# Tail of the last layer: final post-norm of the second token tile, its sum of squares, and the output stores

A Trainium2 kernel in raw Bass, reviewed for correctness before it was run.

## The reference

~~~python
import math
import jax, jax.numpy as jnp
from jax import lax
import numpy as np
D_MODEL = 1024
BATCH = 1
SEQ = 256
DEPTH = 2
N_HEADS = 8
QK_NOPE_DIM = 64
QK_ROPE_DIM = 32
V_HEAD_DIM = 64
Q_LORA_RANK = 384
KV_LORA_RANK = 256
ROPE_THETA = 10000.0
Q_BLOCK = 128
CONV_CHANNELS = 512
CONV_WIDTH = 31
POOL_WINDOWS = (2, 4, 8, 16)
POOL_GROUPS = 4
POOL_CHANNELS = 512
POOL_GROUP_DIM = POOL_CHANNELS // POOL_GROUPS
N_BRANCHES = 3
D_FF = -(-8 * D_MODEL // (3 * 256)) * 256
EPS = 1e-6
IN_WIDTHS = (Q_LORA_RANK, KV_LORA_RANK, QK_ROPE_DIM, 2 * CONV_CHANNELS, POOL_CHANNELS, N_BRANCHES * D_MODEL)
D_IN = sum(IN_WIDTHS)
kernel_name = "hybrid_mla_conformer_pool_gated_block"
def rms_norm(x, g):
    x32 = x.astype(jnp.float32)
    y = x32 * lax.rsqrt(jnp.mean(x32 * x32, axis=-1, keepdims=True) + EPS)
    return (y * g.astype(jnp.float32)).astype(x.dtype)
def layer_norm(x, g, b):
    x32 = x.astype(jnp.float32)
    mu = jnp.mean(x32, axis=-1, keepdims=True)
    xc = x32 - mu
    y = xc * lax.rsqrt(jnp.mean(xc * xc, axis=-1, keepdims=True) + EPS)
    return (y * g.astype(jnp.float32) + b.astype(jnp.float32)).astype(x.dtype)
def rope_tables(positions):
    inv_freq = ROPE_THETA ** (-jnp.arange(0, QK_ROPE_DIM, 2, dtype=jnp.float32) / QK_ROPE_DIM)
    ang = positions.astype(jnp.float32)[..., None] * inv_freq
    return jnp.cos(ang), jnp.sin(ang)
def apply_rope(x, cos, sin):
    x32 = x.astype(jnp.float32)
    half = x32.shape[-1] // 2
    x1, x2 = x32[..., :half], x32[..., half:]
    out = jnp.concatenate([x1 * cos - x2 * sin, x2 * cos + x1 * sin], axis=-1)
    return out.astype(x.dtype)
def mla_branch(c_q, c_kv, k_rope_raw, cos, sin, q_norm, w_uq, kv_norm, w_uk, w_uv, w_o):
    B, S, _ = c_q.shape
    q = (rms_norm(c_q, q_norm) @ w_uq).reshape(B, S, N_HEADS, QK_NOPE_DIM + QK_ROPE_DIM)
    q_nope = q[..., :QK_NOPE_DIM]
    q_rope = apply_rope(q[..., QK_NOPE_DIM:], cos[:, :, None, :], sin[:, :, None, :])
    c_kv_n = rms_norm(c_kv, kv_norm)
    k_nope = (c_kv_n @ w_uk).reshape(B, S, N_HEADS, QK_NOPE_DIM)
    v = (c_kv_n @ w_uv).reshape(B, S, N_HEADS, V_HEAD_DIM)
    k_rope = apply_rope(k_rope_raw, cos, sin)
    nb = S // Q_BLOCK
    qn_blocks = q_nope.reshape(B, nb, Q_BLOCK, N_HEADS, QK_NOPE_DIM).transpose(1, 0, 2, 3, 4)
    qr_blocks = q_rope.reshape(B, nb, Q_BLOCK, N_HEADS, QK_ROPE_DIM).transpose(1, 0, 2, 3, 4)
    starts = jnp.arange(nb, dtype=jnp.int32) * Q_BLOCK
    key_idx = jnp.arange(S, dtype=jnp.int32)
    scale = 1.0 / math.sqrt(QK_NOPE_DIM + QK_ROPE_DIM)
    def attend(args):
        qn, qr, start = args
        s = jnp.einsum('bqhd,bkhd->bhqk', qn, k_nope) + jnp.einsum('bqhr,bkr->bhqk', qr, k_rope)
        s = s.astype(jnp.float32) * scale
        q_idx = start + jnp.arange(Q_BLOCK, dtype=jnp.int32)
        causal = key_idx[None, :] <= q_idx[:, None]
        s = jnp.where(causal[None, None], s, -jnp.inf)
        p = jax.nn.softmax(s, axis=-1).astype(v.dtype)
        return jnp.einsum('bhqk,bkhd->bqhd', p, v)
    o = lax.map(attend, (qn_blocks, qr_blocks, starts))
    o = o.transpose(1, 0, 2, 3, 4).reshape(B, S, N_HEADS * V_HEAD_DIM)
    return o @ w_o
def conv_branch(u, conv_w, conv_b, ln_g, ln_b, w_out):
    a, g = jnp.split(u, 2, axis=-1)
    h = a * jax.nn.sigmoid(g)
    h = lax.conv_general_dilated(h, conv_w[:, None, :], window_strides=(1,),
                                 padding=[(CONV_WIDTH - 1, 0)],
                                 dimension_numbers=('NWC', 'WIO', 'NWC'),
                                 feature_group_count=CONV_CHANNELS) + conv_b
    h = jax.nn.silu(layer_norm(h, ln_g, ln_b))
    return h @ w_out
def pool_branch(u, pool_w, pool_scale, w_out):
    B, S, _ = u.shape
    u32 = u.astype(jnp.float32).reshape(B, S, POOL_GROUPS, POOL_GROUP_DIM)
    cs = jnp.cumsum(u32, axis=1)
    t = jnp.arange(S, dtype=jnp.int32)
    outs = []
    for gi, w in enumerate(POOL_WINDOWS):
        c = cs[:, :, gi]
        lag = jnp.pad(c, ((0, 0), (w, 0), (0, 0)))[:, :S]
        count = jnp.minimum(t + 1, w).astype(jnp.float32)[None, :, None]
        outs.append((c - lag) / count)
    pooled = jnp.stack(outs, axis=2)
    d = (pooled - u32).astype(u.dtype)
    m = jnp.einsum('bsgc,gcd->bsgd', d, pool_w).reshape(B, S, POOL_CHANNELS) * pool_scale
    return m @ w_out
def mixer_sublayer(x, cos, sin, norm_pre, w_in, q_norm, w_uq, kv_norm, w_uk, w_uv, w_attn_o,
                   conv_w, conv_b, conv_ln_g, conv_ln_b, w_conv_o, pool_w, pool_scale, w_pool_o,
                   w_mix_o, norm_post):
    B, S, D = x.shape
    h = rms_norm(x, norm_pre)
    z = h @ w_in
    split_at = [int(v) for v in np.cumsum(IN_WIDTHS)[:-1]]
    c_q, c_kv, k_r, u_conv, u_pool, gate_logits = jnp.split(z, split_at, axis=-1)
    y_attn = mla_branch(c_q, c_kv, k_r, cos, sin, q_norm, w_uq, kv_norm, w_uk, w_uv, w_attn_o)
    y_conv = conv_branch(u_conv, conv_w, conv_b, conv_ln_g, conv_ln_b, w_conv_o)
    y_pool = pool_branch(u_pool, pool_w, pool_scale, w_pool_o)
    gates = jax.nn.sigmoid(gate_logits.astype(jnp.float32)).astype(x.dtype).reshape(B, S, N_BRANCHES, D)
    merged = gates[:, :, 0] * y_attn + gates[:, :, 1] * y_conv + gates[:, :, 2] * y_pool
    return rms_norm(merged @ w_mix_o, norm_post)
def ffn_sublayer(x, norm_pre, w_gate, w_up, w_down, norm_post):
    h = rms_norm(x, norm_pre)
    y = (jax.nn.silu(h @ w_gate) * (h @ w_up)) @ w_down
    return rms_norm(y, norm_post)
def setup_inputs(seed: int = 0) -> dict:
    key = jax.random.key(seed)
    ks = jax.random.split(key, 32)
    L, D = DEPTH, D_MODEL
    def dense(k, shape, fan_in):
        return jax.random.normal(k, shape, jnp.float32) * fan_in ** -0.5
    def gain(k, shape):
        return 1.0 + 0.02 * jax.random.normal(k, shape, jnp.float32)
    x = jax.random.normal(ks[0], (BATCH, SEQ, D), jnp.float32)
    offsets = jax.random.randint(ks[1], (BATCH, 1), 0, 4096, dtype=jnp.int32)
    positions = offsets + jnp.arange(SEQ, dtype=jnp.int32)[None, :]
    return {
        "x": x,
        "positions": positions,
        "mix_norm_pre": gain(ks[2], (L, D)),
        "w_in": dense(ks[3], (L, D, D_IN), D),
        "q_norm": gain(ks[4], (L, Q_LORA_RANK)),
        "w_uq": dense(ks[5], (L, Q_LORA_RANK, N_HEADS * (QK_NOPE_DIM + QK_ROPE_DIM)), Q_LORA_RANK),
        "kv_norm": gain(ks[6], (L, KV_LORA_RANK)),
        "w_uk": dense(ks[7], (L, KV_LORA_RANK, N_HEADS * QK_NOPE_DIM), KV_LORA_RANK),
        "w_uv": dense(ks[8], (L, KV_LORA_RANK, N_HEADS * V_HEAD_DIM), KV_LORA_RANK),
        "w_attn_o": dense(ks[9], (L, N_HEADS * V_HEAD_DIM, D), N_HEADS * V_HEAD_DIM),
        "conv_w": dense(ks[10], (L, CONV_WIDTH, CONV_CHANNELS), CONV_WIDTH),
        "conv_b": 0.02 * jax.random.normal(ks[11], (L, CONV_CHANNELS), jnp.float32),
        "conv_ln_g": gain(ks[12], (L, CONV_CHANNELS)),
        "conv_ln_b": 0.02 * jax.random.normal(ks[13], (L, CONV_CHANNELS), jnp.float32),
        "w_conv_o": dense(ks[14], (L, CONV_CHANNELS, D), CONV_CHANNELS),
        "pool_w": dense(ks[15], (L, POOL_GROUPS, POOL_GROUP_DIM, POOL_GROUP_DIM), POOL_GROUP_DIM),
        "pool_scale": 1.0 + 0.1 * jax.random.normal(ks[16], (L, POOL_CHANNELS), jnp.float32),
        "w_pool_o": dense(ks[17], (L, POOL_CHANNELS, D), POOL_CHANNELS),
        "w_mix_o": dense(ks[18], (L, D, D), D),
        "mix_norm_post": gain(ks[19], (L, D)),
        "ffn_norm_pre": gain(ks[20], (L, D)),
        "w_gate": dense(ks[21], (L, D, D_FF), D),
        "w_up": dense(ks[22], (L, D, D_FF), D),
        "w_down": dense(ks[23], (L, D_FF, D), D_FF),
        "ffn_norm_post": gain(ks[24], (L, D)),
    }
def reference(x, positions, mix_norm_pre, w_in, q_norm, w_uq, kv_norm, w_uk, w_uv, w_attn_o,
              conv_w, conv_b, conv_ln_g, conv_ln_b, w_conv_o, pool_w, pool_scale, w_pool_o,
              w_mix_o, mix_norm_post, ffn_norm_pre, w_gate, w_up, w_down, ffn_norm_post):
    cos, sin = rope_tables(positions)
    h = x
    for l in range(DEPTH):
        h = h + mixer_sublayer(h, cos, sin, mix_norm_pre[l], w_in[l], q_norm[l], w_uq[l], kv_norm[l],
                               w_uk[l], w_uv[l], w_attn_o[l], conv_w[l], conv_b[l], conv_ln_g[l],
                               conv_ln_b[l], w_conv_o[l], pool_w[l], pool_scale[l], w_pool_o[l],
                               w_mix_o[l], mix_norm_post[l])
        h = h + ffn_sublayer(h, ffn_norm_pre[l], w_gate[l], w_up[l], w_down[l], ffn_norm_post[l])
    return h
_drawn_inputs = setup_inputs
def setup_inputs(seed=0):
    import zlib
    import numpy as np
    out = dict(_drawn_inputs(seed))
    spreads = {}
    factors = {'q_norm': 8.0,
     'kv_norm': 8.0,
     'conv_ln_g': 12.088,
     'conv_ln_b': 21.094,
     'ffn_norm_post': 3.576,
     'pool_scale': 3.719}
    for name, (base, spread) in spreads.items():
        noise = np.random.default_rng([zlib.crc32(name.encode()), seed]).standard_normal(out[name].shape)
        drawn = base * np.exp(spread * noise) if base else spread * noise
        out[name] = __import__('jax').numpy.asarray(drawn.astype(out[name].dtype))
    for name, factor in factors.items():
        out[name] = (out[name] * factor).astype(out[name].dtype)
    return out
~~~

## The kernel before

This version passed the check below.

Parts that the change does not touch are left out, as marked.

~~~python
from contextlib import ExitStack
import concourse.bass as bass
import numpy as np
from concourse import mybir
F32 = mybir.dt.float32
F32R = mybir.dt.float32r
I32 = mybir.dt.int32
ALU = mybir.AluOpType
ACT = mybir.ActivationFunctionType
AX_X = mybir.AxisListType.X
P = 128
LAYERS, SEQ, D = 2, 256, 1024
TOK = SEQ // P
KD = D // P
HEADS, NOPE, ROPE, VDIM = 8, 64, 32, 64
QK = NOPE + ROPE
HR = ROPE // 2
Q_RANK, KV_RANK = 384, 256
CONV, TAPS = 512, 31
CT = CONV // P
POOL_WINDOWS = (2, 4, 8, 16)
D_FF = 2816
FT = D_FF // P
EPS = 1e-6
MASKED = -2.0 ** 127
LARGEST = 3.4028234e38
TWO_PI = 6.283185307179586
PI_BELOW = 3.1415925
ROUND = 12582912.0
TURN = (6.28125, 0.0019350051879882812, 3.01991598196e-07)
WU = 1024
RING = 5
(U_G, U_A, U_CQ, U_CKV, U_Q, U_POOL, U_K, U_V, U_GATE, U_POOLO, U_ATTNO, U_CONVO, U_MIX, U_FFN,
 U_LAST, U_DOWN, UNITS) = (0, 4, 8, 12, 16, 19, 23, 24, 25, 49, 53, 57, 61, 69, 109, 113, 135)
CKV_W = KV_RANK + ROPE
FULL_CHUNKS = 5
LAST_W = D_FF - 512 * FULL_CHUNKS
CHUNKS = FULL_CHUNKS + 1
BLK = 32
QUADS = P // BLK
HEAD_MOVES = QUADS * (QK // BLK)
POOL_LO = {(l, u) for l in range(LAYERS) for u in (U_FFN, U_FFN + 1)}
# ... lines 43 to 45 left out
WHOLE = 2
HALVED = 2
# ... lines 48 to 51 left out
FIRST_ORDER = ("X0", "X2", "X1", "X3")
PAIR = (("G", "CQ", "Q", "K", "GATE0", "GATE2", "GATE4", "POOLO", "ATTNO", "CONVO", "MIX",
# ... lines 54 to 56 left out
WIDE = ("MIX", "DOWN")
WARM = 6
LAST_UNIT = (
# ... lines 60 to 63 left out
FULL = (len(PAIR[0]), len(PAIR[1]) - len(WIDE))
FREED = tuple(len(uses) - len(WIDE) for uses in PAIR)
# ... lines 66 to 71 left out
TP = (["X0", "X1", "X2", "X3", "HC0", "HC1", "CQ0", "CQ1",
       "MT0", "MT1", "V0", "V1", "M0", "M1", "M2", "M3", "F0", "F1", "F2", "F3"])
TPN = {name: n for n, name in enumerate(TP)}
T_USES = len(TP)
HI_OF = [n for n in TP if n[:2] != "HC"]
MUL_OF = [n for n in TP if n[0] in "XF"]
TP_FULL = T_USES // 2
TP_GIVEN = 2
M_Q, M_D, M_STAT = 0, 1, 2
M_USES = 3
R_X, R_CQ, R_CKV, R_MIX, R_F, R_DOWN, NSTAT = 0, 2, 4, 6, 8, 10, 12
STAT_WIDTH = [D, D, Q_RANK, Q_RANK, KV_RANK, KV_RANK, D, D, D, D, D, D]
C_PRE, C_PREF, C_QN, C_KVN, C_PS, C_CB, C_LG, C_LB, C_CW, NPAR = 0, 8, 16, 19, 21, 25, 29, 33, 37, 161
K_ID, K_FREQ, K_ONE, K_MASK, K_BAND, NCONST = 0, 128, 144, 272, 528, 2064
BANDW = SEQ + P
H_CQ, H_CKV, H_O, H_POOL, H_CONV = 0, 3, 5, 9, 13
STEPS = HEADS // 2 * TOK
TAP_ORDER = [(c, k) for k in range(TAPS) for c in range(CT)]
GATES = 24
# ... lines 91 to 95 left out
P_OUT = tuple(U_GATE + 4 * hp + 15 for hp in range(HEADS // 2))
MT_AFTER = 2
# ... lines 98 to 106 left out
def build(nc, W, pool_w, par_d, const_d, gain_d, x_d, xc_d, pos_d, out_d):
    with ExitStack() as ctx:
        def sb(name, shape, dt=F32):
            return ctx.enter_context(nc.sbuf_tensor(name, shape, dt))
        def sem(name):
            return ctx.enter_context(nc.semaphore(name))
# ... lines 113 to 129 left out
        qk = sb("qk", [P, 2, TOK, HEADS * QK])
        v_sb = sb("v_sb", [P, TOK, HEADS * VDIM])
        diag = sb("diag", [P, SEQ])
        cos2 = sb("cos2", [P, TOK, ROPE])
        sin2 = sb("sin2", [P, TOK, ROPE])
        ang = sb("ang", [P, 6, TOK, HR])
        pos_i = sb("pos_i", [P, TOK], I32)
        pos_f = sb("pos_f", [P, TOK])
        ssq = sb("ssq", [P, LAYERS * NSTAT])
        mean2 = sb("mean2", [P, LAYERS * NSTAT])
        rstd_all = sb("rstd", [P, LAYERS * NSTAT])
        cvar = sb("cvar", [P, TOK])
        crstd = sb("crstd", [P, TOK])
        half = sb("half", [P, 1])
        minus = sb("minus", [P, 1])
        rhalf = sb("rhalf", [P, LAYERS * TOK])
        nmx = sb("nmx", [P, 2, 2])
        rsum = sb("rsum", [P, 2, 2])
        rinv = sb("rinv", [P, 2, 2])
        end_sq = sb("end_sq", [P, 2])
        q_sb, k_sb = qk[:, 0], qk[:, 1]
        qk_flat = qk[:, :, :, :].rearrange("p a t n -> p (a t n)")
        turned_p = qk_flat[:, 768:1536]
        pT = [qk_flat[:, 1536 + 768 * b:1536 + 768 * (b + 1)] for b in range(2)] + [
            buf[:, H_CONV + CT:H_CONV + CT + 3, :].bitcast(F32).rearrange("p k n -> p (k n)") for buf in (hT_hi, hT_lo)]
        junk = qk_flat[:, 0:D]
        pooled = sg[:, :, :].rearrange("p t n -> p (t n)").rearrange("p (g n) -> p g n", g=4)
        u_sb, hc = u_hc[:, 0], u_hc[:, 1]
        q_t = gates[:, :, 2 * D:3 * D].rearrange("p t (h s) -> p t h s", h=HEADS)
        k_t = u_hc[:, :, :, :].rearrange("p b c (t h j) -> p (b c) t h j", t=TOK, h=HEADS)
        turned_q = [gates[:, i // 2, 512 * (i % 2):512 * (i % 2 + 1)] for i in range(QK // BLK)]
        turned_k = [gates[:, 0, D:D + 512], gates[:, 1, D:D + 512], gates[:, 0, D + 512:2 * D]]
        placed_q = [qk_flat[:, 512 * i:512 * (i + 1)] for i in range(QUADS - 1)] + [gates[:, 1, 512:1024]]
        turned_r, placed_r = u_sb[:, 0, :], u_sb[:, 1, :]
        rope_a, rope_b = hc[:, 0, :], hc[:, 1, :]
        xc = hc[:, :, :].rearrange("p t n -> p (t n)").rearrange("p (c n) -> p c n", c=CT)
        sq = sg[:, :, :].rearrange("p t n -> p (t n)").rearrange("p (c n) -> p c n", c=CT)
        hid = u_sb
        x_cols = gates[:, :, 2 * D - KD:3 * D]
        turned, placed = (gates[:, i, 0:D].rearrange("p (q t k j) -> p q t k j", q=QUADS, t=TOK, k=4)
                          for i in range(2))
        cq = gates[:, :, D:D + Q_RANK + CKV_W]
        csum, cprod = (u_sb[:, i, :].rearrange("p (a n) -> p a n", a=2) for i in range(2))
        ident = const[:, K_ID:K_ID + P]
        ones = const[:, K_ONE:K_ONE + P]
        mask = const[:, K_MASK:K_MASK + SEQ]
        acc = ctx.enter_context(nc.psum_tensor("acc", [P, 4, 512], F32))
        tp = ctx.enter_context(nc.psum_tensor("tp", [P, 2, 512], F32))
        misc = ctx.enter_context(nc.psum_tensor("misc", [P, 2, 512], F32))
        raw_in = [sem(f"raw_in{s}") for s in range(RING)]
        first_in = [sem(f"first_in{h}") for h in range(2)]
        halves_in = [sem(f"halves_in{h}") for h in range(2)]
        halved_hi = sem("halved_hi")
        halved_lo = sem("halved_lo")
        first_scaled = sem("first_scaled")
        hi_done = sem("hi_done")
        lo_done = sem("lo_done")
        pool_lo = sem("pool_lo")
# ... lines 188 to 208 left out
        x_ready = [sem(f"x_ready{t}") for t in range(TOK)]
        ssq_done = sem("ssq_done")
        r_done = sem("r_done")
        mean_done = sem("mean_done")
        gain_in = sem("gain_in")
        pw_in = sem("pw_in")
        yg_done = sem("yg_done")
        half_full = sem("half_full")
        last_silu = sem("last_silu")
        turn_done = sem("turn_done")
        place_in = sem("place_in")
        hid_hi = sem("hid_hi")
        hid_lo = sem("hid_lo")
        half_sq = sem("half_sq")
        half_mean = sem("half_mean")
        pad_zero = sem("pad_zero")
        rope_step = sem("rope_step")
        q_roped = sem("q_roped")
        k_roped = sem("k_roped")
        k_nope = sem("k_nope")
        r_turned = sem("r_turned")
        r_out = sem("r_out")
        r_in = sem("r_in")
        r_hi = sem("r_hi")
        r_lo = sem("r_lo")
        q_turned = sem("q_turned")
        k_turned = sem("k_turned")
        q_in = sem("q_in")
        q_stored = sem("q_stored")
        k_in = [sem(f"k_in{i}") for i in range(2)]
        conv_dve = sem("conv_dve")
# ... lines 240 to 257 left out
        p_in = [sem(f"p_in{b}") for b in range(2)]
        summed = sem("summed")
        merged = sem("merged")
        stored = sem("stored")
        between_p = [nc.dram_tensor(f"between_p{n}", (QUADS, P, 6 * BLK), F32, kind="Internal").ap() for n in range(2)]
        between_r = nc.dram_tensor("between_r", (QUADS, P, TOK * KV_RANK // QUADS), F32, kind="Internal").ap()
        block = ctx.enter_context(nc.Block())
        def tokens(t):
            return slice(t * P, (t + 1) * P)
        def shared(n):
            return qk_flat[:, 0:2 * P] if n % 2 == 0 else qk_flat[:, 2 * P:6 * P]
        def probs(n, i):
            return shared(n).rearrange("p (k i n) -> p i k n", i=2, n=P)[:, i]
        def p_blocks(buf):
            return buf.rearrange("p (q a i j) -> p q a i j", q=QUADS, a=3, i=2)
        def split3(ap, a):
            return ap.rearrange("p (a b) -> p a b", a=a)
        def f(ap):
            return ap.bitcast(F32)
        def lo_ready(eng, g):
            eng.wait_ge(pool_lo if on_pool(g) else lo_done, lo_count(g))
        def acc_full(eng, l, b, use):
            pair, t = b // 2, b % 2
            if use in WIDE:
                pair, t = 0, b // 2
            if t == 0:
                eng.wait_ge(full[pair], l * FULL[pair] + fulls(pair, use))
            else:
                eng.wait_ge(unit_used, l * UNITS + LAST_UNIT[pair][use] + 1)
        def acc_freed(eng, l, b, use):
            eng.wait_ge(free[b], l * FREED[b // 2] + freed(b // 2, use) + 1)
        def tp_filled(eng, l, n):
            eng.wait_ge(tp_full[n % 2], l * TP_FULL + n // 2 + 1 - TP_GIVEN)
        def tp_emptied(eng, l, n):
            eng.wait_ge(tp_free[n % 2], l * (T_USES // 2) + n // 2 + 1)
        def hid_tiles(j):
            return slice(4 * j, min(4 * j + 4, FT))
# ... lines 295 to 297 left out
        def hid_part(dst, j, t):
            return dst[:, hid_tiles(j), tokens(t)].rearrange("p k (q j) -> p k q j", q=QUADS)
        def move_keys(eng, l, part):
            for h in range(2):
                eng.wait_ge(misc_full[h], l * 2 + 1)
            for i in range(HEAD_MOVES // 2 * part, HEAD_MOVES // 2 * (part + 1)):
                c, q = divmod(i, QUADS)
                eng.wait_ge(k_turned, l * (QK // BLK) + c + 1)
                eng.dma_start(u_hc[BLK * c:BLK * (c + 1), q // 2, q % 2, :], turned_k[c][BLK * q:BLK * (q + 1), :]
                              ).then_inc(k_in[part], 16)
# ... lines 308 to 311 left out
        def r_part(dst, t):
            return dst[:, H_CKV:H_CKV + KV_RANK // P, tokens(t)].rearrange("p k (q j) -> p k q j", q=QUADS)
        def hi_stored(eng, l, n):
            given = l == 0 and TP[n] in FIRST_ORDER
            eng.wait_ge(tp_hi, l * len(HI_OF) + (FIRST_ORDER if given else HI_OF).index(TP[n]) + 1)
        def misc_emptied(eng, l, b, use):
            eng.wait_ge(misc_free[b], l * M_USES + use + 1)
        def stat_ready(eng, l, n):
            eng.wait_ge(r_done, l * NSTAT + n + 1)
        def given_x(name):
            t, h = divmod(int(name[1:]), 2)
            return x_cols[:, t, KD + 512 * h:KD + 512 * (h + 1)]
        def rstd(l, n):
            return rstd_all[:, l * NSTAT + n:l * NSTAT + n + 1]
        @block.sync
        def _(sp):
            def load_columns(t, piece):
                edges = (0 if t == 0 else KD, KD + 2 * P, KD + 4 * P, KD + D)
                c = slice(edges[piece], edges[piece + 1])
                sp.dma_start(x_cols[:, t, c], xc_d[t * P:(t + 1) * P, c]).then_inc(xc_in[t][piece], 16)
            for piece in range(2):
                for t in range(TOK):
                    load_columns(t, piece)
            def load(l, u, width):
                g = l * UNITS + u
                if RING <= g < RING + WHOLE:
                    sp.wait_ge(unit_used, g - RING + 1)
                elif g >= RING:
                    lo_ready(sp, g - RING)
                if g == HALVED:
                    for h in range(2):
                        c = slice(512 * h, 512 * (h + 1))
                        sp.dma_start(raw[:, g, c], W[g * P:(g + 1) * P, c]).then_inc(halves_in[h], 16)
                    return
                sp.dma_start(raw[:, g % RING, 0:width], W[g * P:(g + 1) * P, 0:width]
                             ).then_inc(raw_in[g % RING], 16)
            def load_gain(l, n):
                if l or n:
                    sp.wait_ge(yg_done, l * 8 + n * 4)
                sp.dma_start(gain[:, :], gain_d[l * 2 + n:l * 2 + n + 1, :].to_broadcast((P, D))
                             ).then_inc(gain_in, 16)
            def load_pool_weights(l):
                if l:
                    tp_filled(sp, l - 1, TPN["MT1"])
                sp.dma_start(pw_sb[:, :], pool_w[l * P:(l + 1) * P, :]).then_inc(pw_in, 16)
            def place(l, j, q):
                sp.wait_ge(turn_done, TOK * (l * CHUNKS + j + 1))
                if l or j:
                    sp.wait_ge(hid_lo, TOK * (l * CHUNKS + j))
                width = (hid_tiles(j).stop - 4 * j) * BLK
                for c in range(QUADS):
                    src, dst = (gates[BLK * at:BLK * (at + 1), i, D // QUADS * to:D // QUADS * (to + 1)]
                                .rearrange("p (t n) -> p t n", t=TOK)[:, :, 0:width]
                                for i, at, to in ((0, q, c), (1, c, q)))
                    sp.dma_start(dst, src).then_inc(place_in, 16)
            def blocks_out(between, turned, ready, count, out):
                sp.wait_ge(ready, count)
                sp.dma_start(between.rearrange("q p m -> p q m"),
                             turned.rearrange("p (q m) -> p q m", q=QUADS)).then_inc(out, 16)
            def blocks_in(between, placed, out, count, landed):
                sp.wait_ge(out, 16 * count)
                for q in range(QUADS):
                    sp.dma_start(placed[BLK * q:BLK * (q + 1), :].rearrange("f (a m) -> f a m", a=QUADS),
                                 between[q].rearrange("(a f) m -> f a m", a=QUADS)).then_inc(landed, 16)
            for l in range(LAYERS):
                for u in range(0 if l else 1, UNITS):
# ... lines 378 to 385 left out
                    if l == 0 and u == U_G + 4:
                        for t in range(TOK):
                            sp.dma_start(x[:, t, :], x_d[t * P:(t + 1) * P, :]).then_inc(x_in[t], 16)
                    if u == U_POOL:
                        load_pool_weights(l)
                    if u == U_GATE + 5:
                        move_keys(sp, l, 1)
                    if u == U_K:
                        blocks_out(between_r, turned_r, r_turned, TOK * (l + 1), r_out)
                    if u == U_GATE:
                        blocks_in(between_r, placed_r, r_out, l + 1, r_in)
                    for hp, after in enumerate(P_OUT):
                        if u == after:
                            if 2 * l + hp // 2:
                                sp.wait_ge(p_in[hp % 2], 16 * QUADS * (2 * l + hp // 2))
                            blocks_out(between_p[hp % 2], turned_p, p_turned, l * STEPS + 2 * hp + 2, p_out)
                        if u == after + 1:
                            blocks_in(between_p[hp % 2], pT[hp], p_out, l * HEADS // 2 + hp + 1, p_in[hp % 2])
                    if u == U_CQ:
                        load_gain(l, 0)
                    if u == U_FFN + 12:
                        load_gain(l, 1)
            for t in range(TOK):
                for h in range(2):
                    sp.wait_ge(x_ready[t], 4 * (LAYERS - 1) + 3 + h)
                    k = slice(512 * h, 512 * (h + 1))
                    sp.dma_start(out_d[t * P:(t + 1) * P, k], x[:, t, k]).then_inc(stored, 16)
            sp.wait_ge(stored, 16 * 2 * TOK)
        @block.tensor
        def _(pe):
            def mm3(out, a_hi, a_lo, b_hi, b_lo, start, stop):
                pe.matmul(out, a_hi, b_hi, start=start, stop=False)
                pe.matmul(out, a_hi, b_lo, start=False, stop=False)
                return pe.matmul(out, a_lo, b_hi, start=False, stop=stop)
            XT, HT = (xT_hi, xT_lo), (hT_hi, hT_lo)
            def tok_mm(g, t, kts, width, banks, srcT, first, last):
                s_hi, s_lo = srcT
                s = g % RING
                for i, kt in enumerate(kts):
                    for j, b in enumerate(banks):
                        c = (i * len(banks) + j) * width
                        mm = mm3(b, s_hi[:, kt, tokens(t)], s_lo[:, kt, tokens(t)],
                                 w_hi[:, s, c:c + width], w_lo[:, s, c:c + width], kt == first, kt == last)
# ... lines 429 to 432 left out
            for l in range(LAYERS):
# ... lines 434 to 436 left out
                def bank_free(b, use):
# ... lines 438 to 440 left out
                    if last in WIDE:
                        pe.wait_ge(x_ready[b // 2], (l if i else l - 1) * 4 + 2 * WIDE.index(last) + b % 2 + 1)
                    elif last:
                        pe.wait_ge(free[b], l * FREED[pair] + freed(pair, use))
# ... lines 445 to 476 left out
                def x_transposes(l, name, t):
                    for h in range(2):
                        pe.wait_ge(x_ready[t], l * 4 + (h + 1 if name == "F" else h - 1))
                        n = l * T_USES + TPN[f"{name}{2 * t + h}"]
                        b = n % 2
# ... lines 482 to 775 left out
        def _(act):
# ... lines 777 to 780 left out
            for l in range(LAYERS):
# ... lines 782 to 882 left out
                for t in range(TOK):
                    bank(2 + t, "CKV")
                    act.activation(cq[:, t, Q_RANK:Q_RANK + CKV_W], acc[:, 2 + t, 0:CKV_W], ACT.Copy,
                                   scale=rstd(l, R_X + t)).then_inc(free[2 + t], 1)
                his(20, 22)
                for t in range(TOK):
# ... lines 889 to 897 left out
                his(22, 23)
                act.wait_ge(ssq_done, l * NSTAT + R_MIX)
                for half_ in range(2):
                    for t in range(TOK):
                        bank(t, "Q")
                        src, done = ((acc, free), (misc, misc_free))[half_]
                        act.activation(q_sb[:, t, 384 * half_:384 * (half_ + 1)], src[:, t, 0:384], ACT.Copy,
                                       scale=stat(R_CQ + t)).then_inc(done[t], 1)
                act.wait_ge(r_in, 16 * QUADS * (l + 1))
                for t in range(TOK):
                    act.activation(r_part(hT_hi, t), r_placed(t), ACT.Copy).then_inc(r_hi, 1)
                his(23, 26)
                act.wait_ge(r_lo, TOK * (l + 1))
                for t in range(TOK):
                    bank(2 + t, "POOL")
                    act.activation(u_sb[:, t, :], acc[:, 2 + t, :], ACT.Copy,
                                   scale=rstd(l, R_X + t)).then_inc(free[2 + t], 1)
                def store_q(q):
                    act.wait_ge(q_in, 16 * HEAD_MOVES * (l + 1))
                    src = placed_q[q][0:QK, :].rearrange("p (t h j) -> p t h j", t=TOK, h=HEADS)
                    act.activation(q_t[0:QK, :, :, q * BLK:(q + 1) * BLK], src, ACT.Copy).then_inc(q_stored, 1)
                his(26, 27)
                for t in range(TOK):
                    bank(t, "K")
                    act.activation(k_sb[:, t, :].rearrange("p (h d) -> p h d", h=HEADS)[:, :, 0:NOPE],
                                   acc[:, t, :].rearrange("p (h d) -> p h d", h=HEADS), ACT.Copy,
                                   scale=stat(R_CKV + t)).then_inc(k_nope, 1)
                    act.wait_ge(k_nope, l * TOK + (t + 1))
                    act.sem_inc(free[t], 1)
                for h in range(2):
                    act.wait_ge(misc_full[h], l * 2 + 1)
                    act.activation(pooled[:, 2 * h:2 * h + 2, :], split3(misc[:, h, :], 2),
                                   ACT.Copy).then_inc(misc_free[h], 1)
                his(27, 28)
                for t in range(TOK):
                    bank(2 + t, "V")
                    act.activation(v_sb[:, t, :], acc[:, 2 + t, :], ACT.Copy,
                                   scale=rstd(l, R_CKV + t)).then_inc(free[2 + t], 1)
                his(28, 29)
                def conv_square():
                    act.wait_ge(centred, l + 1)
                    act.activation(sq[:, :, :], xc, ACT.Square).then_inc(sq_done, 1)
                def conv_silu():
                    act.wait_ge(scaled_done, l + 1)
# ... lines 942 to 944 left out
                    act.wait_ge(csilu, l * CT + CT)
                    act.activation(hT_hi[:, H_CONV:H_CONV + CT, :], sq[:, :, :], ACT.Copy).then_inc(conv_hi, 1)
                def share_out(n):
                    act.wait_ge(inv_done, l * STEPS + (n + 1))
# ... lines 949 to 1001 left out
                def hi_hidden(j):
                    act.wait_ge(place_in, 16 * QUADS * QUADS * (l * CHUNKS + j + 1))
                    for t in range(TOK):
                        act.activation(hid_part(hT_hi, j, t), placed_for(j, t), ACT.Copy).then_inc(hid_hi, 1)
                his(74, 77)
                for t in range(TOK):
# ... lines 1008 to 1024 left out
                    acc_freed(act, l, 2 + t, "F4")
                    act.activation(sg[:, t, 0:LAST_W], acc[:, t, 0:LAST_W], ACT.Silu, scale=rstd(l, R_F + t)
                                   ).then_inc(last_silu, 1)
                act.preload_act_table(ACT.Sigmoid)
                his(117, 121)
                hi_hidden(4)
                his(121, 128)
                hi_hidden(5)
                his(128, 135)
            wide_square(LAYERS - 1, R_DOWN, 0, "DOWN")
            i = LAYERS * NSTAT - 1
            act.wait_ge(half_full, 1)
            act.wait_ge(ssq_done, i)
            act.activation(junk[:, 0:512], acc[:, 2, :], ACT.Square, scale=D ** -0.5,
                           accum_out=end_sq[:, 0:1]).then_inc(half_sq, 1)
            act.wait_ge(half_sq, 1)
            acc_full(act, LAYERS - 1, 2, "DOWN")
            act.activation(junk[:, 0:512], acc[:, 3, :], ACT.Square, scale=D ** -0.5,
                           accum_out=ssq[:, i:i + 1]).then_inc(ssq_done, 1)
        @block.vector
        def _(dve):
            dve.memset(diag[:, :], 0.0).then_inc(zeros_set, 1)
            dve.memset(hcT[:, :, 0:TAPS - 1], 0.0).then_inc(pad_zero, 1)
            def post_norm(l, t, which):
                n = (R_MIX, R_DOWN)[which] + t
                at = l * 8 + which * 4 + 2 * t
                dve.wait_ge(gain_in, 16 * (2 * l + which + 1))
                for h in range(2):
                    if at == 8 * LAYERS - 2 and h == 0:
                        dve.wait_ge(half_sq, 1)
                    else:
                        dve.wait_ge(ssq_done, l * NSTAT + n + 1)
                    k = slice(512 * h, 512 * (h + 1))
                    dve.tensor_tensor(acc[:, 2 * t + h, :], acc[:, 2 * t + h, :], gain[:, k], ALU.mult
                                      ).then_inc(yg_done, 1)
                stat_ready(dve, l, n)
                for h in range(2):
                    k = slice(512 * h, 512 * (h + 1))
                    dve.wait_ge(yg_done, at + h + 1)
                    dve.scalar_tensor_tensor(out=x[:, t, k], in0=acc[:, 2 * t + h, :], scalar=rstd(l, n),
                                             in1=x[:, t, k], op0=ALU.mult, op1=ALU.add).then_inc(x_ready[t], 1)
            for l in range(LAYERS):
                base = l * UNITS
                def lo(u):
                    g = base + u
                    if on_pool(g):
                        return
                    s, width = g % RING, unit_width(u)
                    dve.wait_ge(hi_done, hi_count(g))
                    for first, end, col in unit_scales(u) or []:
                        ins = dve.scalar_tensor_tensor(
                            out=w_lo[:, s, first:end], in0=raw[:, s, first:end], scalar=par[:, l, col:col + 1],
                            in1=f(w_hi[:, s, first:end]), op0=ALU.mult, op1=ALU.subtract)
                    if not unit_scales(u):
                        ins = dve.tensor_tensor(w_lo[:, s, 0:width], raw[:, s, 0:width], f(w_hi[:, s, 0:width]),
                                                ALU.subtract)
                    ins.then_inc(lo_done, 1)
# ... lines 1082 to 1084 left out
                def scaled(name, tiles, width, col):
# ... lines 1086 to 1089 left out
                    v = split3(v, tiles)
                    dve.tensor_tensor(v, v, g, ALU.mult).then_inc(mul_done, 1)
                def lo_T(name, dst, src_hi):
                    n = TPN[name]
# ... lines 1094 to 1108 left out
                def rope(dst, src):
# ... lines 1110 to 1113 left out
                    a, b = (buf[:, 0:TOK * n * ROPE].rearrange("p (t n d) -> p t n d", t=TOK, n=n)
                            for buf in (rope_a, rope_b))
                    dve.tensor_tensor(a, src, c, ALU.mult).then_inc(rope_step, 1)
                    dve.tensor_tensor(b[:, :, :, 0:HR], src[:, :, :, HR:ROPE], s0, ALU.mult).then_inc(rope_step, 1)
                    dve.tensor_tensor(b[:, :, :, HR:ROPE], src[:, :, :, 0:HR], s1, ALU.mult).then_inc(rope_step, 1)
                    done[0] += 3
                    dve.wait_ge(rope_step, done[0])
# ... lines 1121 to 1176 left out
                for t in range(TOK):
# ... lines 1178 to 1180 left out
                    dve.scalar_tensor_tensor(out=hc[:, t, :], in0=acc[:, 2 + t, :], scalar=rstd(l, R_X + t),
                                             in1=sg[:, t, :], op0=ALU.mult, op1=ALU.mult).then_inc(free[2 + t], 1)
                los(10, 12)
                for t in range(TOK):
# ... lines 1185 to 1261 left out
                def conv_scale():
                    dve.wait_ge(spread, l + 1)
                    dve.tensor_tensor(xc, xc, misc[:, 1:2, 0:SEQ].to_broadcast((P, CT, SEQ)),
                                      ALU.mult).then_inc(misc_free[1], 1)
                    misc_emptied(dve, l, 1, M_STAT)
                    dve.sem_inc(scaled_done, 1)
# ... lines 1268 to 1301 left out
                def tile_sum(src, which):
                    dve.tensor_tensor(cprod[:, :, :], src[:, 0:2, :], src[:, 2:4, :], ALU.add).then_inc(csum_done, 1)
                    dve.wait_ge(csum_done, l * 4 + 2 * which + 1)
                    dve.tensor_tensor(csum[:, which, :], cprod[:, 0, :], cprod[:, 1, :], ALU.add
# ... lines 1306 to 1317 left out
                def merge(h):
                    for t in range(TOK):
# ... lines 1320 to 1322 left out
                        dve.tensor_tensor(gates[:, t, 512 * h:512 * (h + 1)], g,
                                          gates[:, t, 2 * D + 512 * h:2 * D + 512 * (h + 1)],
                                          ALU.add).then_inc(merged, 1)
                los(53, 55)
                for h in range(2):
# ... lines 1328 to 1386 left out
                def hidden(t, use):
# ... lines 1388 to 1392 left out
                    dve.scalar_tensor_tensor(out=hid[:, t, :], in0=acc[:, 2 + t, :],
                                             scalar=rstd(l, R_F + t), in1=sg[:, t, :],
                                             op0=ALU.mult, op1=ALU.mult).then_inc(free[2 + t], 1)
                for t in range(TOK):
                    hidden(t, "F0")
# ... lines 1398 to 1405 left out
                    turn(j, 2)
                los(113, 117)
                dve.wait_ge(turn_done, TOK * (l * CHUNKS + 5))
                for t in range(TOK):
                    bank(t, "FL")
                    dve.wait_ge(last_silu, l * TOK + t + 1)
                    dve.scalar_tensor_tensor(out=hid[:, t, 0:LAST_W], in0=acc[:, t, LAST_W:2 * LAST_W],
                                             scalar=rstd(l, R_F + t), in1=sg[:, t, 0:LAST_W],
                                             op0=ALU.mult, op1=ALU.mult).then_inc(free[t], 1)
                los(117, 121)
                turn(5, 0)
                lo_hidden(4)
                los(121, 128)
                lo_hidden(5)
                los(128, 135)
            for t in range(TOK):
                post_norm(LAYERS - 1, t, 1)
        @block.gpsimd
        def _(pool):
            pool.memset(half[:, :], -0.5).then_inc(half_set, 1)
            pool.memset(minus[:, :], -1.0).then_inc(half_set, 1)
            pool.wait_ge(half_set, 2)
            linked = [0]
            def link(ins):
                linked[0] += 1
                ins.then_inc(setup, 1)
                pool.wait_ge(setup, linked[0])
            def angles():
                link(pool.tensor_copy(pos_f[:, :], pos_i[:, :]))
                freq = const[:, K_FREQ:K_FREQ + HR]
                for t in range(TOK):
                    link(pool.tensor_scalar(ang[:, 0, t, :], freq, pos_f[:, t:t + 1], None, ALU.mult))
                for which, shift in ((4, 0.0), (5, 0.25)):
                    turns, back, part = ang[:, 1], ang[:, 2], ang[:, 3]
                    link(pool.tensor_scalar(turns, ang[:, 0], 1.0 / TWO_PI, shift, ALU.mult, ALU.add))
                    link(pool.tensor_scalar(turns, turns, ROUND, None, ALU.add))
                    link(pool.tensor_scalar(turns, turns, ROUND, None, ALU.subtract))
# ... lines 1443 to 1450 left out
            for l in range(LAYERS):
                base = l * UNITS
                def norm(n, at=None):
                    i = (l if at is None else at) * NSTAT + n
                    pool.wait_ge(ssq_done, i + 1)
                    by = float(QK) if n in (R_CQ, R_CQ + 1) else 1.0
                    pool.tensor_scalar(mean2[:, i:i + 1], ssq[:, i:i + 1], by / STAT_WIDTH[n], by * EPS,
                                       ALU.mult, ALU.add).then_inc(mean_done, 1)
                    pool.wait_ge(mean_done, i + 1)
                    pool.tensor_tensor(rstd_all[:, i:i + 1], mean2[:, i:i + 1], half[:, :], ALU.pow
                                       ).then_inc(r_done, 1)
                def lo(u):
                    g = base + u
# ... lines 1464 to 1483 left out
                for t in range(TOK):
                    i = l * NSTAT + R_X + t
                    stat_ready(pool, l, R_X + t)
                    pool.tensor_scalar(rhalf[:, l * TOK + t:l * TOK + t + 1], rstd_all[:, i:i + 1], 0.5, 0.0,
                                       ALU.mult, ALU.add).then_inc(rhalf_done, 1)
                if l == 0:
                    pool.wait_ge(const_in, 16)
# ... lines 1491 to 1502 left out
                for n in range(STEPS):
                    pool.wait_ge(exp_done, l * STEPS + (n + 1))
                    pool.tensor_tensor(rinv[:, n % 2, :], rsum[:, n % 2, :], minus[:, :].to_broadcast((P, 2)),
                                       ALU.pow).then_inc(inv_done, 1)
                pool.wait_ge(var_in, l + 1)
                pool.tensor_tensor(crstd[:, :], cvar[:, :], half[:, :].to_broadcast((P, TOK)), ALU.pow
                                   ).then_inc(cstd, 1)
                for h in range(2):
                    for t in range(TOK):
                        acc_freed(pool, l, 2 * h + t, "ATTNO")
                        s = gates[:, t, 2 * D + 512 * h:2 * D + 512 * (h + 1)]
                        pool.tensor_tensor(s, s, gates[:, t, 512 * h:512 * (h + 1)], ALU.add
                                           ).then_inc(summed, 1)
                norm(R_MIX)
                lo(U_FFN)
                lo(U_FFN + 1)
                norm(R_MIX + 1)
                norm(R_F)
                norm(R_F + 1)
            norm(R_DOWN, LAYERS - 1)
            i = LAYERS * NSTAT - 1
            pool.wait_ge(half_sq, 1)
            pool.tensor_scalar(end_sq[:, 1:2], end_sq[:, 0:1], 1.0, EPS, ALU.mult, ALU.add).then_inc(half_mean, 1)
            pool.wait_ge(half_mean, 1)
            pool.wait_ge(ssq_done, i + 1)
            pool.tensor_tensor(mean2[:, i:i + 1], ssq[:, i:i + 1], end_sq[:, 1:2], ALU.add).then_inc(mean_done, 1)
            pool.wait_ge(mean_done, i + 1)
            pool.tensor_tensor(rstd_all[:, i:i + 1], mean2[:, i:i + 1], half[:, :], ALU.pow).then_inc(r_done, 1)
def unit_width(u):
    if U_CQ <= u < U_CKV:
        return 2 * Q_RANK
    if U_CKV <= u < U_Q:
        return 2 * CKV_W
    if U_Q <= u < U_POOL:
        return HEADS * QK
    return WU
def weight_stream(a):
    out = np.zeros((LAYERS, UNITS, P, WU), np.float32)
    def put(u0, w, per):
        L, K, n = w.shape
        t = w.reshape(L, K // (P * per), per, P, n).transpose(0, 1, 3, 2, 4)
        out[:, u0:u0 + K // (P * per), :, 0:per * n] = t.reshape(L, K // (P * per), P, per * n)
    w = a["w_in"]
# ... lines 1546 to 1592 left out
def kernel(**inputs):
# ... lines 1594 to 1607 left out
    args = [nc.dram_tensor(name, v.shape, mybir.dt.from_np(v.dtype), kind="ExternalInput").ap()
            for name, v in arrays.items()]
    out = nc.dram_tensor("out_rows", (SEQ, D), F32, kind="ExternalOutput").ap()
# ... lines 1611 to 1614 left out
~~~

## The change

The change shortens the serial chain after the last down-projection matmul. VectorE multiplies the two PSUM halves by the gain into an SBUF buffer, `end_y`, while ScalarE is still squaring them. GpSimd turns the first half's sum plus epsilon into a root, which ScalarE plants in the last column of bank 2, so that one 513-element Square yields the complete mean and one power gives `rstd`. The last tile is then normalised and stored in four quarters, issued alternately from the SP and ACT queues.

~~~diff
--- before.py
+++ after.py
@@ -141,13 +141,14 @@
         cvar = sb("cvar", [P, TOK])
         crstd = sb("crstd", [P, TOK])
         half = sb("half", [P, 1])
         minus = sb("minus", [P, 1])
+        root = sb("root", [P, 1])
         rhalf = sb("rhalf", [P, LAYERS * TOK])
         nmx = sb("nmx", [P, 2, 2])
         rsum = sb("rsum", [P, 2, 2])
         rinv = sb("rinv", [P, 2, 2])
-        end_sq = sb("end_sq", [P, 2])
+        end_sq = sb("end_sq", [P, 3])
         q_sb, k_sb = qk[:, 0], qk[:, 1]
         qk_flat = qk[:, :, :, :].rearrange("p a t n -> p (a t n)")
         turned_p = qk_flat[:, 768:1536]
         pT = [qk_flat[:, 1536 + 768 * b:1536 + 768 * (b + 1)] for b in range(2)] + [
@@ -168,8 +169,9 @@
         x_cols = gates[:, :, 2 * D - KD:3 * D]
         turned, placed = (gates[:, i, 0:D].rearrange("p (q t k j) -> p q t k j", q=QUADS, t=TOK, k=4)
                           for i in range(2))
         cq = gates[:, :, D:D + Q_RANK + CKV_W]
+        end_y = cacc[:, :, :].rearrange("p c n -> p (c n)")
         csum, cprod = (u_sb[:, i, :].rearrange("p (a n) -> p a n", a=2) for i in range(2))
         ident = const[:, K_ID:K_ID + P]
         ones = const[:, K_ONE:K_ONE + P]
         mask = const[:, K_MASK:K_MASK + SEQ]
@@ -220,8 +222,9 @@
         hid_hi = sem("hid_hi")
         hid_lo = sem("hid_lo")
         half_sq = sem("half_sq")
         half_mean = sem("half_mean")
+        root_in = sem("root_in")
         pad_zero = sem("pad_zero")
         rope_step = sem("rope_step")
         q_roped = sem("q_roped")
         k_roped = sem("k_roped")
@@ -269,8 +272,12 @@
         def probs(n, i):
             return shared(n).rearrange("p (k i n) -> p i k n", i=2, n=P)[:, i]
         def p_blocks(buf):
             return buf.rearrange("p (q a i j) -> p q a i j", q=QUADS, a=3, i=2)
+        def last_part(eng, n):
+            eng.wait_ge(x_ready[1], 4 * (LAYERS - 1) + 2 + n + 1)
+            k = slice(D // 4 * n, D // 4 * (n + 1))
+            eng.dma_start(out_d[P:2 * P, k], x[:, 1, k]).then_inc(stored, 16)
         def split3(ap, a):
             return ap.rearrange("p (a b) -> p a b", a=a)
         def f(ap):
             return ap.bitcast(F32)
@@ -404,14 +411,15 @@
                     if u == U_CQ:
                         load_gain(l, 0)
                     if u == U_FFN + 12:
                         load_gain(l, 1)
-            for t in range(TOK):
-                for h in range(2):
-                    sp.wait_ge(x_ready[t], 4 * (LAYERS - 1) + 3 + h)
-                    k = slice(512 * h, 512 * (h + 1))
-                    sp.dma_start(out_d[t * P:(t + 1) * P, k], x[:, t, k]).then_inc(stored, 16)
-            sp.wait_ge(stored, 16 * 2 * TOK)
+            for h in range(2):
+                sp.wait_ge(x_ready[0], 4 * (LAYERS - 1) + 3 + h)
+                k = slice(512 * h, 512 * (h + 1))
+                sp.dma_start(out_d[0:P, k], x[:, 0, k]).then_inc(stored, 16)
+            for n in range(0, 4, 2):
+                last_part(sp, n)
+            sp.wait_ge(stored, 16 * 6)
         @block.tensor
         def _(pe):
             def mm3(out, a_hi, a_lo, b_hi, b_lo, start, stop):
                 pe.matmul(out, a_hi, b_hi, start=start, stop=False)
@@ -1036,12 +1044,17 @@
             act.wait_ge(half_full, 1)
             act.wait_ge(ssq_done, i)
             act.activation(junk[:, 0:512], acc[:, 2, :], ACT.Square, scale=D ** -0.5,
                            accum_out=end_sq[:, 0:1]).then_inc(half_sq, 1)
-            act.wait_ge(half_sq, 1)
+            act.wait_ge(root_in, 1)
+            act.wait_ge(yg_done, 8 * LAYERS - 1)
+            act.activation(acc[:, 2, 511:512], end_sq[:, 2:3], ACT.Copy).then_inc(root_in, 1)
+            act.wait_ge(root_in, 2)
             acc_full(act, LAYERS - 1, 2, "DOWN")
-            act.activation(junk[:, 0:512], acc[:, 3, :], ACT.Square, scale=D ** -0.5,
-                           accum_out=ssq[:, i:i + 1]).then_inc(ssq_done, 1)
+            act.activation(junk[:, 0:513], acc[:, 2:4, :].rearrange("p a n -> p (a n)")[:, 511:1024], ACT.Square,
+                           scale=D ** -0.5, accum_out=ssq[:, i:i + 1]).then_inc(ssq_done, 1)
+            for n in range(1, 4, 2):
+                last_part(act, n)
         @block.vector
         def _(dve):
             dve.memset(diag[:, :], 0.0).then_inc(zeros_set, 1)
             dve.memset(hcT[:, :, 0:TAPS - 1], 0.0).then_inc(pad_zero, 1)
@@ -1049,12 +1062,9 @@
                 n = (R_MIX, R_DOWN)[which] + t
                 at = l * 8 + which * 4 + 2 * t
                 dve.wait_ge(gain_in, 16 * (2 * l + which + 1))
                 for h in range(2):
-                    if at == 8 * LAYERS - 2 and h == 0:
-                        dve.wait_ge(half_sq, 1)
-                    else:
-                        dve.wait_ge(ssq_done, l * NSTAT + n + 1)
+                    dve.wait_ge(ssq_done, l * NSTAT + n + 1)
                     k = slice(512 * h, 512 * (h + 1))
                     dve.tensor_tensor(acc[:, 2 * t + h, :], acc[:, 2 * t + h, :], gain[:, k], ALU.mult
                                       ).then_inc(yg_done, 1)
                 stat_ready(dve, l, n)
@@ -1062,8 +1072,21 @@
                     k = slice(512 * h, 512 * (h + 1))
                     dve.wait_ge(yg_done, at + h + 1)
                     dve.scalar_tensor_tensor(out=x[:, t, k], in0=acc[:, 2 * t + h, :], scalar=rstd(l, n),
                                              in1=x[:, t, k], op0=ALU.mult, op1=ALU.add).then_inc(x_ready[t], 1)
+            def last_norm():
+                at = 8 * LAYERS - 2
+                dve.wait_ge(gain_in, 16 * 2 * LAYERS)
+                dve.wait_ge(half_full, 1)
+                dve.tensor_tensor(end_y[:, 0:512], acc[:, 2, :], gain[:, 0:512], ALU.mult).then_inc(yg_done, 1)
+                acc_full(dve, LAYERS - 1, 2, "DOWN")
+                dve.tensor_tensor(end_y[:, 512:D], acc[:, 3, :], gain[:, 512:D], ALU.mult).then_inc(yg_done, 1)
+                stat_ready(dve, LAYERS - 1, R_DOWN + 1)
+                for j in range(4):
+                    k = slice(D // 4 * j, D // 4 * (j + 1))
+                    dve.wait_ge(yg_done, at + j // 2 + 1)
+                    dve.scalar_tensor_tensor(out=x[:, 1, k], in0=end_y[:, k], scalar=rstd(LAYERS - 1, R_DOWN + 1),
+                                             in1=x[:, 1, k], op0=ALU.mult, op1=ALU.add).then_inc(x_ready[1], 1)
             for l in range(LAYERS):
                 base = l * UNITS
                 def lo(u):
                     g = base + u
@@ -1417,15 +1440,16 @@
                 lo_hidden(4)
                 los(121, 128)
                 lo_hidden(5)
                 los(128, 135)
-            for t in range(TOK):
-                post_norm(LAYERS - 1, t, 1)
+            post_norm(LAYERS - 1, 0, 1)
+            last_norm()
         @block.gpsimd
         def _(pool):
             pool.memset(half[:, :], -0.5).then_inc(half_set, 1)
             pool.memset(minus[:, :], -1.0).then_inc(half_set, 1)
-            pool.wait_ge(half_set, 2)
+            pool.memset(root[:, :], 0.5).then_inc(half_set, 1)
+            pool.wait_ge(half_set, 3)
             linked = [0]
             def link(ins):
                 linked[0] += 1
                 ins.then_inc(setup, 1)
@@ -1521,14 +1545,14 @@
                 norm(R_F + 1)
             norm(R_DOWN, LAYERS - 1)
             i = LAYERS * NSTAT - 1
             pool.wait_ge(half_sq, 1)
-            pool.tensor_scalar(end_sq[:, 1:2], end_sq[:, 0:1], 1.0, EPS, ALU.mult, ALU.add).then_inc(half_mean, 1)
+            pool.tensor_scalar(end_sq[:, 1:2], end_sq[:, 0:1], float(D), D * EPS, ALU.mult, ALU.add
+                               ).then_inc(half_mean, 1)
             pool.wait_ge(half_mean, 1)
+            pool.tensor_tensor(end_sq[:, 2:3], end_sq[:, 1:2], root[:, :], ALU.pow).then_inc(root_in, 1)
             pool.wait_ge(ssq_done, i + 1)
-            pool.tensor_tensor(mean2[:, i:i + 1], ssq[:, i:i + 1], end_sq[:, 1:2], ALU.add).then_inc(mean_done, 1)
-            pool.wait_ge(mean_done, i + 1)
-            pool.tensor_tensor(rstd_all[:, i:i + 1], mean2[:, i:i + 1], half[:, :], ALU.pow).then_inc(r_done, 1)
+            pool.tensor_tensor(rstd_all[:, i:i + 1], ssq[:, i:i + 1], half[:, :], ALU.pow).then_inc(r_done, 1)
 def unit_width(u):
     if U_CQ <= u < U_CKV:
         return 2 * Q_RANK
     if U_CKV <= u < U_Q:
~~~

## The check

The check is the build for the chip, then a run in the instruction-level simulator with its race detector on. The run must end, and the outputs must be finite and agree with the reference within bounds. The ways it can end:

A. it passes
B. a data race: two accesses to the same memory (SBUF, PSUM or DRAM) that nothing orders, a PSUM bank conflict among them
C. a semaphore race: a wait that different increments can meet, or an increment or clear that is not ordered with a wait and can change what the wait sees
D. deadlock or hang: instructions wait on each other for ever, whether the build finds the cycle, the simulator stops, or the run times out
E. NaN or inf turns up in an output or on the way
F. wrong values: finite, but they differ from the reference by more than the check allows
G. a read of memory that was never written or still holds another tile's data, or an access out of bounds
H. the build refuses the kernel: no space, an operand or instruction that the hardware rules do not allow, or a check of the builder such as low-precision accumulation
I. the chip stops the program with an error

## The review, before the run

**PSUM banks 2 and 3 at the tail (least trusted).** The old `post_norm` held VectorE behind ScalarE with `dve.wait_ge(half_sq, 1)` for half 0 and `ssq_done` for half 1. It needed that because it overwrote `acc` in place.

`last_norm` waits only for the producer. `dve.wait_ge(half_full, 1)` comes before its read of `acc[:, 2, :]`, and `acc_full(dve, LAYERS - 1, 2, "DOWN")` comes before its read of `acc[:, 3, :]`. ScalarE starts its first Square on the same `half_full`, and its second Square after the same `acc_full`.

- **Bank 2:** ACT's Square of `acc[:, 2, :]` and DVE's `end_y[:, 0:512]` product have no order between them. DVE may be delayed by `post_norm(LAYERS - 1, 0, 1)`, but that call waits for `ssq_done` 23, not for `half_sq`.
- **Bank 3:** ACT reads columns 511:1024 of the flattened pair, and DVE reads `acc[:, 3, :]`. Neither waits for the other. DVE's 16th `yg_done` is not awaited by ACT, and `ssq_done` 24 is not awaited by DVE before its product.

The bytes are only read, so values are not at risk in an ordinary memory model. The Trainium skill's "PSUM — Partial Sum Buffer" says that two different engines on one bank and quadrant collide even when both only read. All 128 partitions are used here, so every quadrant is shared. In the code shown, no other place has ACT and DVE reading one bank unordered. The `FL` use, for example, has `dve.wait_ge(last_silu, ...)`. The open question is whether the detector counts read against read.

**The planted column.** ACT writes `acc[:, 2, 511:512]` after `root_in` 1 and `yg_done` 15. Fourteen `yg_done` increments precede `last_norm`: 8 in layer 0, 4 for MIX, 2 for tile 0. The 15th is exactly DVE's bank 2 product, so that read is closed. ACT's own earlier read is closed through `half_sq`, `half_mean` and `root_in`. `root_in` 2 orders the Copy before the second Square. PE has finished bank 2 at `half_full`.

**Semaphores.**
- `root_in` gets one increment from Pool, then one from ACT, which first waited for 1. No ambiguity.
- `ssq_done` ends at 24 and `r_done` at 24, as `stat_ready` wants.
- `mean_done` loses its last increment, and the remaining waits reach 23 only.
- `x_ready[1]` is 6 before the tail and then rises 7 to 10. `last_part` waits for 6 + n + 1, which matches.
- `stored` gets 2 + 2 + 2 DMAs, so 96 is the full total.
- `half_set` gets three increments and the wait is 3.

**Deadlock.** DVE's tile 0 norm needs ACT's `wide_square` and Pool's `norm(R_DOWN, ...)`. Both precede the new waits in their streams. ACT's wait for 15 needs only DVE's first product. No cycle is visible.

**Buffers.** `junk[:, 0:513]` fits in 1024 columns, and its second write follows the first through Pool's chain. `end_y` reuses `cacc`, whose allocation and last uses are not shown. They belong to the mixer, with the whole FFN in between. The `end_y` reads wait for 15 and then 16. The DMA quarters are disjoint from the quarters still being written.

**Numerics.** The planted value is sqrt(D·S0 + D·EPS). Squared with `scale=D ** -0.5` it gives S0 + EPS, and the other 512 elements add half 1. Columns 0 to 511 are counted once, in S0. Dropping the `mean2` step is right.

**Build rules.** The PSUM write is fp32, and each DVE product has one PSUM input. The stores from ACT use a queue that may issue plain DMAs. SBUF grows by only a few bytes, though it looks nearly full.

Chances: A 35, B 54, C 2, D 2, E 1, F 2, G 1, H 3, I 0.
Forecast: B

## The result

The version failed with a data race.

~~~text
PsumBankConflict: PSUM bank conflict (core 0): Activation READ(acc) and the earlier DVE READ(acc) both use PSUM bank 2, partitions 0-31, and nothing orders them: the earlier instruction is DVE instruction #852 and engine Activation is only synchronized with DVE instructions through #847. Two engines may not access one 2048-byte PSUM bank within the same 32-partition quadrant at the same time, reads included and whether or not their bytes overlap (here partitions 0-127 on DVE and 0-127 on Activation): the bank is one single-ported RAM per partition and the hardware does not arbitrate. On trn2 the NEFF runs to completion and NRT reports TRAINIUM_NC_ERROR_TYPE_PSUM_COLLISION (NRT_EXEC_COMPLETED_WITH_ERR, code 1004), a colliding read can return corrupted data and a colliding Activation or DVE write is mostly dropped; measured for every pairing of a PE write, an Activation read or write and a DVE read or write in one block, clean across quadrants and across banks. Order the two with a semaphore wait, or put them on different banks. (neuron-cc's scheduler fences such pairs, in a pass concourse does not run; Tile serializes the accesses to each PSUM bank.)
Prior Instruction I-8221 : DVE TensorTensor wait:S[half_full]>=1 out=[dt.float32@cacc_set:[[1024, 128], [1, 512]]] in=[dt.float32@acc_set+1024:[[2048, 128], [1, 512]], dt.float32@gain_set:[[1024, 128], [1, 512]]] op=AluOpType.mult  update:S[yg_done]++1
Current Instruction I-6485 : ACT Activation wait:S[ssq_done]>=23 out=[dt.float32@qk_set:[[3072, 128], [1, 512]], dt.float32@end_sq_set:[[3, 128], [1, 1]]] in=[dt.float32@acc_set+1024:[[2048, 128], [1, 512]], 0, 0.03125, 0] func=ActivationFunctionType.Square  update:S[half_sq]++1
~~~

## The repair

A later version passed the same check. Against the failing version:

~~~diff
--- before.py
+++ after.py
@@ -1070,21 +1070,21 @@
                 stat_ready(dve, l, n)
                 for h in range(2):
                     k = slice(512 * h, 512 * (h + 1))
                     dve.wait_ge(yg_done, at + h + 1)
                     dve.scalar_tensor_tensor(out=x[:, t, k], in0=acc[:, 2 * t + h, :], scalar=rstd(l, n),
                                              in1=x[:, t, k], op0=ALU.mult, op1=ALU.add).then_inc(x_ready[t], 1)
             def last_norm():
                 at = 8 * LAYERS - 2
                 dve.wait_ge(gain_in, 16 * 2 * LAYERS)
-                dve.wait_ge(half_full, 1)
+                dve.wait_ge(half_sq, 1)
                 dve.tensor_tensor(end_y[:, 0:512], acc[:, 2, :], gain[:, 0:512], ALU.mult).then_inc(yg_done, 1)
-                acc_full(dve, LAYERS - 1, 2, "DOWN")
+                dve.wait_ge(ssq_done, LAYERS * NSTAT)
                 dve.tensor_tensor(end_y[:, 512:D], acc[:, 3, :], gain[:, 512:D], ALU.mult).then_inc(yg_done, 1)
                 stat_ready(dve, LAYERS - 1, R_DOWN + 1)
                 for j in range(4):
                     k = slice(D // 4 * j, D // 4 * (j + 1))
                     dve.wait_ge(yg_done, at + j // 2 + 1)
                     dve.scalar_tensor_tensor(out=x[:, 1, k], in0=end_y[:, k], scalar=rstd(LAYERS - 1, R_DOWN + 1),
                                              in1=x[:, 1, k], op0=ALU.mult, op1=ALU.add).then_inc(x_ready[1], 1)
             for l in range(LAYERS):
                 base = l * UNITS
~~~

## Why

**The fault.** `last_norm` reads PSUM on VectorE behind the producer only. After the wait for the gain comes `dve.wait_ge(half_full, 1)`, followed by the product of `acc[:, 2, :]` with `gain[:, 0:512]`, written to `end_y[:, 0:512]`. ScalarE also waits for `half_full` (`act.wait_ge(half_full, 1)`), then for `ssq_done` at 23. It then squares the same `acc[:, 2, :]` and increments `half_sq`. VectorE does not wait for `half_sq`, and ScalarE waits for `yg_done` 15 only after that Square. So nothing orders the two reads in either direction.

The message names exactly this pair. The prior instruction is a DVE TensorTensor with `wait:S[half_full]>=1`. It reads `acc_set+1024`, and a row of `acc` is 4 × 512 = 2048 elements, so offset 1024 is bank 2. It writes `cacc_set`, which is `end_y`. The current instruction is an ACT Square with `wait:S[ssq_done]>=23` on the same offset, updating `half_sq`. Activation was synchronized with DVE only through #847, and the product is #852. Both use partitions 0-127, so all four quadrants are shared.

The change dropped the old guard. `post_norm` had `dve.wait_ge(half_sq, 1)` for half 0 of this tile. For half 1 it had `dve.wait_ge(ssq_done, l * NSTAT + n + 1)`, which is 12 + 11 + 1 = 24. Those waits covered two hazards: the in-place overwrite of `acc`, and two engines in one bank. Writing the product to `end_y` removes the first hazard and leaves the second.

**A second pair of the same kind.** The last wait before the product of `acc[:, 3, :]` is `acc_full(dve, LAYERS - 1, 2, "DOWN")`, and no wait before that product follows ScalarE's last Square. ScalarE's last Square reads columns 511 to 1023 of banks 2 and 3 taken together, so it reads all of bank 3. It waits for `root_in` 2, `yg_done` 15 and `acc_full`. No wait orders it with the sixteenth `yg_done`, which the bank 3 product raises. The tool did not report this pair.

**The repair.** `dve.wait_ge(half_sq, 1)` puts the bank 2 product after ScalarE's first Square and removes the reported conflict. `dve.wait_ge(ssq_done, LAYERS * NSTAT)` waits for 24, which only the last Square raises, and so removes the bank 3 pair. The producer waits are not lost: `half_sq` follows ScalarE's wait for `half_full`, and `ssq_done` 24 follows its `acc_full`.

No cycle is added. The first Square needs nothing from `last_norm`. After it, the product raises `yg_done` to 15, which the Copy into column 511 awaits. The last Square needs 15 and not 16.

This is a cure: the accesses can no longer overlap in time. The price is the overlap of VectorE's products with ScalarE's Squares that the change added. The planted root, the single power and the four-part stores stay as they were. Both changed lines are synchronization, and the repair has no others.

**Not settled.** No run shows the first repaired line without the second, so whether the bank 3 pair alone would have been reported is not run. Which wait gave ScalarE its knowledge of DVE through #847 cannot be read off the printed lines.

## On a chip

Yes, if the two reads overlap in time, which can happen because `half_full` may release both engines; the printed lines do not show how far tile 0's norm delays VectorE. The Trainium skill's "PSUM — Partial Sum Buffer" reports ScalarE reads against VectorE reads on one bank and quadrant raising `PSUM_COLLISION` (status 1004) in every measured execute, mostly with wrong data in the colliding readers. Here such data would go into the sum in `end_sq` or the products in `end_y`; this kernel was not run on a chip.

## The review in hindsight

The review was right, and found the pair the tool reported. The deciding step was to compare the old guards with the new waits: `last_norm` "waits only for the producer", and ACT's Square and DVE's product "have no order between them". It then noted that all 128 partitions are used, so every quadrant is shared. It also found the bank 3 pair, which the repair orders as well.

It ruled out a false escape, that `post_norm(LAYERS - 1, 0, 1)` might delay VectorE enough, by noting that this call waits for `ssq_done` 23 and not for `half_sq`.

One real flaw is the doubt left at "The open question is whether the detector counts read against read", with 35 given to a pass. The skill page it cited measures this very pairing of reads, and the check counts a PSUM bank conflict among its data races. A smaller one is "though it looks nearly full" about SBUF: nothing cited there adds up the allocation.

## What to carry to other kernels

When a change sends a result to a new buffer and drops a wait that protected an in-place PSUM update, check whether the wait also kept two engines off one bank. On trn2, ScalarE and VectorE reading the same bank and 32-partition quadrant need an order even though neither writes. Two consumers released by the same producer semaphore are one pattern to look for: follow each bank's accesses pairwise, reads as well as writes, and look for a wait from one access's completion to the other's start.
